# A change to a kernel

A Trainium2 kernel in raw Bass. Each change is traced through the code before it is run; then its result is given, and at the end why.

## The inputs

From the reference program:

~~~python
D_MODEL = 1024
BATCH = 1
SEQ = 256
DEPTH = 2
N_MIXERS = 2
N_META = 16
GDN_HEADS = 8
GDN_HEAD_DIM = 128
GDN_WIDTH = GDN_HEADS * GDN_HEAD_DIM
GDN_CONV = 4
CHUNK = 64
META_PAD = (-N_META) % CHUNK
SC_WIDTH = D_MODEL
SC_CONV = 3
D_FF = 2816
FFN_CONV = 3
N_LAYERS_A = (DEPTH + 1) // 2
N_LAYERS_B = DEPTH // 2
ALPHA = (2.0 * DEPTH) ** 0.25
BETA_INIT = (8.0 * DEPTH) ** -0.25
LN_EPS = 1e-5
RMS_EPS = 1e-6
L2_EPS = 1e-6
DEPTH_2 = 1
FOURIER_GROUPS = 4
FOURIER_WIDTH = D_MODEL // 2
FOURIER_GROUP_DIM = FOURIER_WIDTH // FOURIER_GROUPS
MLA_HEADS = 8
QK_NOPE_DIM = 64
QK_ROPE_DIM = 32
V_HEAD_DIM = (D_MODEL // 2) // MLA_HEADS
Q_LORA_RANK = 384
KV_LORA_RANK = 256
Q_BLOCK = 128
ROPE_THETA = 10000.0
NORM_EPS = 1e-6
N_ADA = 9
W_IN_COLS = FOURIER_WIDTH + Q_LORA_RANK + KV_LORA_RANK + QK_ROPE_DIM + 2 * D_MODEL
SPLIT_1 = FOURIER_WIDTH
SPLIT_2 = SPLIT_1 + Q_LORA_RANK
SPLIT_3 = SPLIT_2 + KV_LORA_RANK
SPLIT_4 = SPLIT_3 + QK_ROPE_DIM
_drawn_inputs = setup_inputs
def setup_inputs(seed=0):
    out = dict(first_inputs(seed))
    for name, value in second_inputs(seed + 1).items():
        if name != "x":
            out[name + "_2"] = value
    return out
def setup_inputs(seed=0):
    import zlib
    import numpy as np
    out = dict(_drawn_inputs(seed))
    spreads = {}
    factors = {'a_norm': 8.0,
     'ada_b_2': 4.644,
     'ffn1_norm_2': 8.0,
     'mix_norm_2': 8.0,
     'q_norm_2': 8.0,
     'w_q_up_2': 8.0,
     'kv_norm_2': 8.0,
     'w_kv_up_2': 4.573,
     'w_mla_out_2': 4.599,
     'ffn2_norm_2': 64.0,
     'final_norm_2': 8.847}
    for name, (base, spread) in spreads.items():
        noise = np.random.default_rng([zlib.crc32(name.encode()), seed]).standard_normal(out[name].shape)
        drawn = base * np.exp(spread * noise) if base else spread * noise
        out[name] = __import__('jax').numpy.asarray(drawn.astype(out[name].dtype))
    for name, factor in factors.items():
        out[name] = (out[name] * factor).astype(out[name].dtype)
    return out
~~~

## The kernel

This version passes the check below. Parts that the changes do not touch are left out, as marked.

~~~python
from contextlib import ExitStack
import numpy as np
import concourse.bass as bass
from concourse import mybir
F32 = mybir.dt.float32
F32R = mybir.dt.float32r
I32 = mybir.dt.int32
ALU = mybir.AluOpType
ACT = mybir.ActivationFunctionType
AX = mybir.AxisListType
P = 128
D = 1024
LINE = 64
ARENA = 1291 * LINE
KT = D // P
SEQ = 256
META = 16
TOK = SEQ + META
D_FF = 2816
FT = D_FF // P
# ... lines 21 to 25 left out
LN_EPS, RMS_EPS, L2_EPS, NORM_EPS = 1e-5, 1e-6, 1e-6, 1e-6
SM_SCALE = 96 ** -0.5
# ... lines 28 to 61 left out
N_A = 262
N_F0 = 260
N_B = 258
N_F1 = 256
SLOTS = 4
SLOT_BLOCKS = FT // 2
# ... lines 68 to 70 left out
        self.name, self.first, self.units, self.blocks = name, first, units, blocks
def plan():
    first, out = 0, []
    for name, units, blocks in [
        ("a_in", 32, KT), ("a_out", 8, KT), ("up0", 2 * FT, KT), ("down0", 16, SLOT_BLOCKS),
        ("b_cx", 16, KT), ("b_gate", 8, KT), ("b_out", 8, KT), ("up1", 2 * FT, KT), ("down1", 16, SLOT_BLOCKS),
        ("up2", 2 * FT, KT), ("down2", 16, SLOT_BLOCKS), ("mix", 48, KT),
        ("up3", 2 * FT, KT), ("down3", 16, SLOT_BLOCKS),
    ]:
# ... lines 80 to 83 left out
PH = {p.name: p for p in PHASES}
UNITS = PHASES[-1].first + PHASES[-1].units
BLOCKS_AFTER = {p.name: q.blocks for p, q in zip(PHASES, PHASES[1:])}
ADA_OPS = 9 * KT
ADA_AT = {"up0": 0, "down0": FT, "b_cx": FT + 6, "b_gate": FT + 10, "up1": FT + 14, "down1": 2 * FT + 14, "up2": 2 * FT + 20}
ADA_TILES, ADA_STEP = 6, 7
EARLY_MODS = 7 * KT
CONV_AT = {"up0": 0, "b_cx": FT, "up1": FT + KT}
GATE_AT = {"up0": 0, "up1": FT, "up2": 2 * FT, "up3": 3 * FT}
LATE_AT = {"up2": 0, "up3": FT}
Y_AT = {0: 0, 1: KT, 2: 2 * KT, 3: 3 * KT, 5: 4 * KT, 7: 5 * KT}
N_SH = SEQ + 2
HID_AT = {"up0": 0, "b_gate": FT, "up1": FT + KT, "up2": 2 * FT + KT, "up3": 3 * FT + KT}
SUMS_AT = {0: 0, 1: 7, 2: 14, 3: 21, 4: 28, 5: 36, 6: 43, 7: 51}
LN_AHEAD = 3
IDLE_PRODUCTS = {0: (3, 4), 1: (3, 4), 2: (3, 4), 3: (3, 4), 5: (3, 4), 7: (0, 0)}
SC_REST, SC_REST2, SC_VAR, SC_GUESS, SC_TMP, SC_RSTD = range(320, 344, 4)
LN_PHASES = ("a_out", "down0", "b_out", "down1")
RAW_TILES = {"a_out": 3, "down0": 2, "b_out": 3, "down1": 2}
# ... lines 103 to 108 stand in the diff
C_PAIR, C_ONE, C_DIAG = C_LEVEL, C_LEVEL + 1, C_LEVEL + TOP
N_CONST = C_LEVEL + LEVELS
_at = 0
def _place(n):
# ... lines 113 to 115 left out
V_ACONV = _place(24 * 4)
V_FCONV = _place(2 * FT * 3)
V_BCONV = _place(KT * 3)
V_LN = _place(8 * KT)
# ... lines 120 to 127 left out
V_INVF = _place(1)
V_SIGN = _place(1)
N_VEC = _at
def build(nc, io):
    ctx = ExitStack()
    with ctx:
        sem = lambda name: ctx.enter_context(nc.semaphore(name))
# ... lines 135 to 145 left out
        whi = new("whi", [P, SLOTS, SLOT_BLOCKS * P], F32R)
        wlo = new("wlo", [P, SLOTS, SLOT_BLOCKS * P], F32R)
# ... lines 148 to 150 left out
        xb = new("xb", [P, KT, TOK])
        hhi = new("hhi", [P, KT, TOK], F32R)
        hlo_at = spot[0]
        hlo = new("hlo", [P, KT, TOK], F32R)
# ... lines 155 to 157 left out
        ahi, alo = aboth[:, 0, :, :], aboth[:, 1, :, :]
        cb = new("cb", [P, D])
        rhi = new("rhi", [P, KT, TOK], F32R)
        rlo = new("rlo", [P, KT, TOK], F32R)
        scale_row = new("scale_row", [P, SEQ])
        rest_sb = new("rest_sb", [P, TOK])
        root_sb = new("root_sb", [P, TOK])
# ... lines 165 to 168 left out
        tb = new("tb", [P, 2, TOK])
        ab = new("ab", [P, 2, TOK])
        sb = new("sb", [P, 2, TOK])
        cm = new("cm", [P, N_CONST, P])
        vec = new("vec", [P, N_VEC])
        small = new("small", [P, 512])
# ... lines 175 to 223 left out
        rt = at("rt", [P, SEQ], F32, ring_at - SEQ * 4)
# ... lines 225 to 234 left out
        ps = [ctx.enter_context(nc.psum_tensor(f"ps{i}", [P, 512], F32)) for i in range(8)]
        raw_loaded = [sem(f"raw_loaded{s}") for s in range(SLOTS)]
        hi_split = sem("hi_split")
        lo_split = sem("lo_split")
        unit_done = sem("unit_done")
        tiles_read = sem("tiles_read")
# ... lines 241 to 245 left out
        f_tap, f_conv, f_gate, hid_hi, hid_ready = sem("f_tap"), sem("f_conv"), sem("f_gate"), sem("hid_hi"), sem("hid_ready")
        mean_mm, xc_ready, sq_ready, var_mm, y_ready, hf_ready = (sem(n) for n in ("mean_mm", "xc_ready", "sq_ready", "var_mm", "y_ready", "hf_ready"))
        sum_ready, guess_ready, eps_ready = sem("sum_ready"), sem("guess_ready"), sem("eps_ready")
        dve_step, act_step = sem("dve_step"), sem("act_step")
        out_ready, out_done = sem("out_ready"), sem("out_done")
        sums = sb[:, 1, :]
        v_ready, sq_sum, rest_col, rest_row, rstd_col, rstd_row = (sem(n) for n in ("v_ready", "sq_sum", "rest_col", "rest_row", "rstd_col", "rstd_row"))
# ... lines 253 to 264 left out
        mods_ready, ls_sq, lat_mm, lat_y, lat_hi, lat_ready = (sem(n) for n in ("mods_ready", "ls_sq", "lat_mm", "lat_y", "lat_hi", "lat_ready"))
        four1, pf_ready, four2, f_hi, f_ready = (sem(n) for n in ("four1", "pf_ready", "four2", "f_hi", "f_ready"))
        q_mm, q_read, k_mm, k_read, v_mm, v_read = (sem(n) for n in ("q_mm", "q_read", "k_mm", "k_read", "v_mm", "v_read"))
        rope_ready, s_mm, m_ready2, p_exp, p_ready, t_mm, t_read, o_mm, o_hi, o_ready, gates_ready, lat_v, lat_guess, late_g, late_u = (sem(n) for n in ("rope_ready", "s_mm", "m_ready2", "p_exp", "p_ready", "t_mm", "t_read", "o_mm", "o_hi", "o_ready", "gates_ready", "lat_v", "lat_guess", "late_g", "late_u"))
# ... lines 269 to 273 left out
        pre_hi, pre_lo, rows_copied, cx_scaled = (sem(n) for n in ("pre_hi", "pre_lo", "rows_copied", "cx_scaled"))
# ... lines 275 to 295 left out
        def ln_gain(i):
            return lambda m: col(V_LN + 2 * i * KT + m)
# ... lines 298 to 300 left out
        def shifts(i):
            return small[:, 3 * KT * i:3 * KT * i + KT].unsqueeze(2).to_broadcast([P, KT, 2])
# ... lines 303 to 320 left out
        def halves_at(bank, n, part=slice(0, P)):
# ... lines 322 to 324 left out
        def split_hi(act, t, s, blocks):
            if not blocks:
                return
            act.wait_ge(raw_loaded[s], t * 16 + 16)
            if not isinstance(t, int) or t:
                act.wait_ge(unit_done, t * SLOTS + (s + 1 - SLOTS))
            nc.scalar.activation(whi[:, s, 0:blocks * P], raw[:, s, 0:blocks * P], ACT.Copy).then_inc(hi_split, 1)
        def split_lo(dve, t, s, blocks):
            if not blocks:
                return
            dve.wait_ge(hi_split, t * SLOTS + (s + 1))
            nc.vector.tensor_tensor(wlo[:, s, 0:blocks * P], raw[:, s, 0:blocks * P],
                                    whi[:, s, 0:blocks * P], ALU.subtract).then_inc(lo_split, 1)
        def steps(eng, phase, body, done=0):
            t0, n = phase.first // SLOTS, phase.units // SLOTS
            after = BLOCKS_AFTER.get(phase.name, 0)
            whole = n if after == phase.blocks else n - 1
            with eng.Fori(done, whole) as i:
                body(i + t0, i, phase.blocks)
            if whole < n:
                body(n - 1 + t0, n - 1, after)
# ... lines 346 to 356 left out
        block = ctx.enter_context(nc.Block())
# ... lines 358 to 413 left out
        def _(act):
# ... lines 415 to 505 left out
            def turned_rows(f):
# ... lines 507 to 509 left out
                for j in range(n):
                    b = b0 + j
                    last = nc.scalar.activation(blocks_at(2, b, 1) if kind else ktm[:, b, :], ps[6][:, j * P:(j + 1) * P], ACT.Copy,
                                                scale=S_(2 if kind else 15)[:, b:b + 1])
# ... lines 514 to 593 left out
            def act_hidden(name, n, taps=None):
                def body(t, i, blocks):
                    for p in range(2):
                        s0, s1 = 2 * p, 2 * p + 1
                        j = i * 2 + p
                        act.wait_ge(unit_done, t * SLOTS + (s0 + 1))
                        if taps is not None:
                            c = j + CONV_AT[name]
                            nc.scalar.activation(tb[:, p, 0:n], ps[s0][:, 0:n], ACT.Copy, scale=col(j * 3 + taps)).then_inc(f_tap, 1)
                            split_hi(act, t + 1, s0, blocks)
                            act.wait_ge(f_conv, c * 2 + 2)
                            nc.scalar.activation(sb[:, p, 0:n], tb[:, p, 0:n], ACT.Silu).then_inc(f_gate, 1)
                        else:
                            nc.scalar.activation(sb[:, p, 0:n], ps[s0][:, 0:n], ACT.Silu).then_inc(f_gate, 1)
                            split_hi(act, t + 1, s0, blocks)
                        split_hi(act, t + 1, s1, blocks)
                        act.wait_ge(tiles_read, t * SLOTS + (SLOTS + s0 + 2))
                        nc.scalar.activation(ahi[:, j, 0:n], ab[:, p, 0:n], ACT.Copy).then_inc(hid_hi, 1)
                steps(act, PH[name], body)
            def act_before_ln(i, name, n):
                phase = PH[name]
                per = 2 if phase.blocks == SLOT_BLOCKS else 1
                t0, k, after = phase.first // SLOTS, phase.units // SLOTS, BLOCKS_AFTER[name]
                if name != "a_out":
                    mine(nc.scalar.activation(small[:, 314:315], eps_of(LN_EPS), ACT.Abs_reciprocal_sqrt))
                def square(m):
                    act.wait_ge(xc_ready, i * KT + m + 1)
                    if m >= 2:
                        act.wait_ge(sq_sum, i * (KT - 1) + max(2, m - 1))
                    nc.scalar.activation(ab[:, m % 2, 0:n], xb[:, m, 0:n], ACT.Square).then_inc(sq_ready, 1)
                    if i == 1:
                        if m == 0:
# ... lines 626 to 631 stand in the diff
                        square(KT - 1)
                    split_hi(act, t0 + u // SLOTS + 1, u % SLOTS, phase.blocks if u // SLOTS < k - 1 else after)
                    tiles = (u + 1) // per
                    if name == "a_out" and u == 2:
                        act.wait_ge(ld_c, 16)
                        nc.scalar.activation(cb[:], cb[:], ACT.Silu).then_inc(c_ready, 1)
# ... lines 638 to 642 left out
                            square(done)
                            done += 1
            def act_norm(i, n, eps, shift, version=None):
                g = groups_of(n)
# ... lines 647 to 653 stand in the diff
                else:
                    act.wait_ge(var_mm, i + 1)
                    nc.scalar.activation(sc(SC_GUESS, g), first_of(5, g), ACT.Abs_reciprocal_sqrt, bias=eps_of(eps)).then_inc(guess_ready, 1)
                if i == 5:
                    act.wait_ge(rstd_row, 5)
                    nc.scalar.activation(scale_row[:, :], ps[7][:, 0:SEQ], ACT.Copy).then_inc(scale_ready, 1)
                if i == 1:
                    act.wait_ge(rest_row, 2)
                    nc.scalar.activation(rest_sb[:, 0:n], ps[6][:, 0:n], ACT.Copy).then_inc(rows_copied, 1)
                    act.wait_ge(rstd_row, 2)
                    nc.scalar.activation(root_sb[:, 0:n], ps[7][:, 0:n], ACT.Copy).then_inc(rows_copied, 1)
                if version:
                    for m in range(KT):
                        if i == 5 and m == KT // 2:
                            split_hi(act, PH["mix"].first // SLOTS + 1, 0, KT)
                        if i == 1 and m >= KT // 2 and m % 2 == 0:
                            split_hi(act, PH["b_cx"].first // SLOTS + 1, m // 2 - 2, KT)
                        act.wait_ge(y_ready, Y_AT[i] + m + 1)
                        nc.scalar.activation(hhi[:, m, 0:n], xb[:, m, 0:n], ACT.Identity, bias=shift(m)).then_inc(rhs_hi, 1)
                if i == 3:
                    nc.scalar.activation(hhi[:, :, SEQ:N_SH], shifts(0), ACT.Copy)
                if i == 1:
                    for s in range(2, SLOTS):
# ... lines 677 to 682 stand in the diff
                                                 scale=a_of(0)(m)).then_inc(rhs_hi, 1)
                        nc.scalar.activation(hf[:, m, 0:n], xb[:, m, 0:n], ACT.Identity, bias=shift(m)).then_inc(hf_ready, 1)
            def act_ln(i, n, version=None):
                act_norm(i, n, LN_EPS, ln_shift(i), version)
            def act_late_norm(i, left, meanwhile=None):
                for m in left:
                    nc.scalar.activation(xb[:, m, 0:SEQ], hf[:, m, 0:SEQ], ACT.Square).then_inc(sq_ready, 1)
# ... lines 690 to 692 left out
                act.wait_ge(var_mm, i + 1)
                nc.scalar.activation(ab[:, 0, 0:SEQ], ps[5][:, 0:SEQ], ACT.Abs_reciprocal_sqrt, bias=eps_of(RMS_EPS)).then_inc(guess_ready, 1)
                mine(nc.scalar.activation(small[:, 312:313], eps_of(RMS_EPS), ACT.Silu))
            def act_hidden_late(name, split_ahead=0):
                def body(t, i, blocks, split=0):
                    for p in range(2):
                        s0, s1 = 2 * p, 2 * p + 1
                        j = i * 2 + p
                        if s0 >= split:
                            split_hi(act, t + 1, s0, blocks)
                        act.wait_ge(late_g, j + (LATE_AT[name] + 1))
                        nc.scalar.activation(sb[:, p, 0:SEQ], tb[:, p, 0:SEQ], ACT.Silu, bias=small[:, 302 + p:303 + p]).then_inc(f_gate, 1)
                        if s1 >= split:
                            split_hi(act, t + 1, s1, blocks)
# ... lines 707 to 714 stand in the diff
                        last = isinstance(j, int) and s == SLOTS - 2
                        split_hi(act, t + 1, s, blocks)
                        if not last:
                            split_hi(act, t + 1, s + 1, blocks)
                        m = j * 2 + s // 2
                        act.wait_ge(tiles_read, t * SLOTS + (SLOTS + s + 2))
                        nc.scalar.activation(sqb[:, m, 0:SEQ], hf[:, m, 0:SEQ], ACT.Square).then_inc(sq_ready, 1)
                        if name == "down2":
                            a_ = 72 + KT + m
                            nc.scalar.activation(rhi[:, m, 0:SEQ], hf[:, m, 0:SEQ], ACT.Copy,
                                                 scale=small[:, a_:a_ + 1] if isinstance(m, int) else small[:, bass.ds(m + (72 + KT), 1)]).then_inc(own_hi, 1)
                        if last:
                            split_hi(act, t + 1, s + 1, blocks)
# ... lines 728 to 748 left out
            def b_gate(t, i, blocks):
                for s in range(SLOTS):
                    split_hi(act, t + 1, s, blocks)
                    act.wait_ge(tiles_read, t * SLOTS + (SLOTS + s + 1))
                    nc.scalar.activation(ahi[:, i * SLOTS + s, 0:N_B], ab[:, s % 2, 0:N_B], ACT.Copy).then_inc(hid_hi, 1)
# ... lines 754 to 759 left out
            act_ln(3, N_F1)
            MIX = PH["mix"]
            M0 = MIX.first // SLOTS
            def mix_splits(u, k=1):
                for v in range(u, u + k):
                    nxt = v + SLOTS
                    split_hi(act, M0 + nxt // SLOTS, nxt % SLOTS, KT)
# ... lines 767 to 776 stand in the diff
            for u in range(X_GA):
                act.wait_ge(unit_done, MIX.first + u + 1)
                b_ = ps[u % SLOTS]
                if u < SLOTS:
# ... lines 781 to 784 left out
                    nc.scalar.activation(dst, dst, ACT.Identity, bias=small[rows, 290 + u:291 + u]).then_inc(mix_shifted, 1)
# ... lines 786 to 848 left out
            for h in range(HEADS + 2):
                if h < HEADS:
# ... lines 851 to 853 left out
                    for c in range(2):
                        last = nc.scalar.activation(pr[:, h % 2, c, :], ps[4 + h % 2][:, c * SEQ:(c + 1) * SEQ], ACT.Exp,
                                                    scale=SM_SCALE, bias=small[:, 112 + 2 * h + c:113 + 2 * h + c],
# ... lines 857 to 898 left out
        def _(dve):
            mine = Steps(dve, dve_step)
            def step(instruction):
                mine(instruction)
                mine.after()
# ... lines 904 to 923 left out
            def conv(u, s):
                t_ = tb[:, s % 2, :]
# ... lines 926 to 1001 left out
            def gate_products(g):
                b0, n = GROUPS[g]
                of = lambda x: x[:, b0:b0 + n, :].rearrange("p b t -> p (b t)")
                kk, kq, scale = gate_places(g)
# ... lines 1006 to 1128 left out
            def dve_residual(norm, name, n, off):
                phase = PH[name]
                per = 2 if phase.blocks == SLOT_BLOCKS else 1
                t0, k, after, raw_tiles = phase.first // SLOTS, phase.units // SLOTS, BLOCKS_AFTER[name], RAW_TILES[name]
                shift, squares = tb[:, 0, 0:n], sb[:, 0, 0:n]
                x_of = lambda m: xb[:, m, 0:n]
# ... lines 1135 to 1137 left out
                def sum_up(m):
# ... lines 1139 to 1141 left out
                    if m > 1:
                        dve.wait_ge(sum_ready, SUMS_AT[norm] + m)
                    nc.vector.tensor_tensor(sums[:, 0:n], x_of(0) if m == 1 else sums[:, 0:n], x_of(m), ALU.add).then_inc(sum_ready, 2 if m == 1 else 1)
                def square_up(m):
                    dve.wait_ge(sq_ready, norm * KT + m + 1)
                    if m > 1:
                        dve.wait_ge(sq_sum, norm * (KT - 1) + m)
                    if m:
                        nc.vector.tensor_tensor(squares, ab[:, 0, 0:n] if m == 1 else squares, ab[:, m % 2, 0:n], ALU.add).then_inc(sq_sum, 2 if m == 1 else 1)
                    if norm == 1:
                        if m == 0:
                            dve.wait_ge(pre_hi, 2)
# ... lines 1154 to 1159 stand in the diff
                def centre_residual(m):
                    step(nc.vector.scalar_tensor_tensor(h_of(m), h_of(m), ALPHA, shift, ALU.mult, ALU.subtract))
                squared = 0
                for m in range(KT):
# ... lines 1164 to 1167 left out
                    bank = ps[(u - per + 1) % SLOTS][:, 0:n]
# ... lines 1169 to 1208 left out
                    if m == raw_tiles - 1:
                        dve.wait_ge(mean_mm, 2 * norm + 1)
# ... lines 1211 to 1213 left out
                        for j in range(raw_tiles):
                            if j == raw_tiles - 1:
                                dve.wait_ge(sum_ready, SUMS_AT[norm] + raw_tiles)
                                step(nc.vector.scalar_tensor_tensor(sums[:, 0:n], shift, -float(raw_tiles), sums[:, 0:n], ALU.mult, ALU.add))
                            nc.vector.tensor_tensor(x_of(j), x_of(j), shift, ALU.subtract).then_inc(xc_ready, 1)
                        centre_residual(m + 1)
                    while m >= raw_tiles and squared <= m:
# ... lines 1221 to 1227 stand in the diff
                    for p in range(2):
                        s0, s1 = 2 * p, 2 * p + 1
                        j = i * 2 + p
                        if taps is not None:
                            c = j + CONV_AT[name]
                            dve.wait_ge(f_tap, c + 1)
                            nc.vector.scalar_tensor_tensor(tb[:, p, 0:n], ps[s0][:, 1:n + 1], col(j * 3 + (taps + 1)),
                                                           tb[:, p, 0:n], ALU.mult, ALU.add).then_inc(f_conv, 1)
                            dve.wait_ge(f_conv, c * 2 + 1)
                            nc.vector.scalar_tensor_tensor(tb[:, p, 0:n], ps[s0][:, 2:n + 2], col(j * 3 + (taps + 2)),
                                                           tb[:, p, 0:n], ALU.mult, ALU.add).then_inc(f_conv, 1)
                        split_lo(dve, t + 1, s0, blocks)
                        dve.wait_ge(f_gate, j + (GATE_AT[name] + 1))
                        dve.wait_ge(unit_done, t * SLOTS + (s1 + 1))
                        off = 0 if taps is None else 2
                        nc.vector.tensor_tensor(ab[:, p, 0:n], sb[:, p, 0:n], ps[s1][:, off:off + n], ALU.mult).then_inc(tiles_read, 2)
                        if name in ADA_AT:
                            dve_ada(i * 2 + (ADA_AT[name] + p), p)
                        dve.wait_ge(hid_hi, j + (HID_AT[name] + 1))
                        nc.vector.tensor_tensor(alo[:, j, 0:n], ab[:, p, 0:n], ahi[:, j, 0:n], ALU.subtract).then_inc(hid_ready, 1)
                        split_lo(dve, t + 1, s1, blocks)
                steps(dve, PH[name], body)
            def dve_norm(i, n, src, eps, gain, shift, version=None, dst=None, meanwhile=None, between=None, amid=None):
# ... lines 1251 to 1322 left out
            rest_of_splits = dve_residual(0, "a_out", N_A, TOK - N_A)
# ... lines 1324 to 1326 left out
            rest_of_splits = dve_residual(1, "down0", N_F0, N_A - N_F0)
# ... lines 1328 to 1385 left out
            rest_of_splits = dve_residual(2, "b_out", N_B, N_F0 - N_B)
            dve_ln(2, N_B, "ln2", splits=rest_of_splits)
            dve_hidden("up1", N_F1, V_FCONV + FT * 3)
            def modulation(g0, g1, norms, gate):
                dve.wait_ge(ada_done, g1)
                step(nc.vector.tensor_tensor(small[:, g0:g1], small[:, 440 + g0:440 + g1], vec[:, V_ADAB + g0:V_ADAB + g1], ALU.add))
                for i in norms:
                    step(nc.vector.scalar_tensor_tensor(small[:, 72 + KT * i:80 + KT * i], small[:, (3 * i + 1) * KT:(3 * i + 2) * KT], 1.0,
                                                        vec[:, V_NORM + KT * i:V_NORM + KT * (i + 1)], ALU.add, ALU.mult))
                step(nc.vector.tensor_scalar(small[:, gate * KT:(gate + 1) * KT], small[:, gate * KT:(gate + 1) * KT], 0.5, None, ALU.mult))
            modulation(0, EARLY_MODS, (0, 1), 2)
# ... lines 1397 to 1405 stand in the diff
                for v in range(u, u + k):
                    nxt = v + SLOTS
                    split_lo(dve, M0 + nxt // SLOTS, nxt % SLOTS, KT)
            def gated_residual(t, i, blocks, per, gate, squares):
# ... lines 1410 to 1432 left out
            def down_squares(name, gate, norm):
                phase = PH[name]
                t0, k, after = phase.first // SLOTS, phase.units // SLOTS, BLOCKS_AFTER.get(name, 0)
# ... lines 1436 to 1460 left out
            def low_parts(which, version, m):
                dve.wait_ge(rhs_hi, RHS_AT[version] + m + 1)
                if m == 0:
                    nc.vector.tensor_tensor(hlo[:, :, SEQ:N_SH], shifts(which), hhi[:, :, SEQ:N_SH], ALU.subtract)
                nc.vector.scalar_tensor_tensor(hlo[:, m, 0:SEQ], hf[:, m, 0:SEQ], a_of(which)(m), hhi[:, m, 0:SEQ],
                                               ALU.mult, ALU.subtract).then_inc(rhs_ready, 1)
            def dve_late_norm(i):
                dve.wait_ge(guess_ready, i + 1)
                v_, y_, t_ = tb[:, 0, 0:SEQ], ab[:, 0, 0:SEQ], sb[:, 0, 0:SEQ]
# ... lines 1470 to 1486 stand in the diff
                        dve.wait_ge(f_gate, j + (GATE_AT[name] + 1))
# ... lines 1488 to 1503 stand in the diff
                    for p in range(2):
                        dve_ada(i * 2 + (ADA_AT[name] - 2 * ADA_STEP + p), p)
                steps(dve, PH[name], body_and_ada if spare else body, ADA_STEP if spare else 0)
            for m in range(KT):
# ... lines 1508 to 1513 stand in the diff
            add_pairs(0, 2, KT // 2)
# ... lines 1515 to 1523 stand in the diff
                b_ = ps[u % SLOTS]
                rows, dst = (slice(64, 96), krot[64:96, :]) if u == 0 else (slice(0, P), lat[:, u - X_LAT, :])
                nc.vector.tensor_copy(small[:, 290 + u:291 + u], b_[:, SEQ:SEQ + 1])
                nc.vector.tensor_tensor(dst, b_[rows, 0:SEQ], scale_row[rows, :], ALU.mult).then_inc(mix_scaled, 1)
# ... lines 1528 to 1531 left out
            rest_of_splits = down_squares("down2", 2, 5)
# ... lines 1533 to 1706 left out
        def _(pe):
            def unit(t, s, blocks, n, rhi, rlo, out=None, first=True, last=True, k0=0, k_wait=None, spare=False):
                pe.wait_ge(lo_split, t * SLOTS + (s + 1))
                if first and not spare:
                    pe.wait_ge(tiles_read, t * SLOTS + (s + 1))
                out = ps[s][:, 0:n] if out is None else out
                for k in range(blocks):
                    if k_wait is not None:
                        k_wait(k)
                    w = slice(k * P, (k + 1) * P)
                    nc.tensor.matmul(out, whi[:, s, w], rhi(k0 + k), start=first and k == 0, stop=False)
                    nc.tensor.matmul(out, whi[:, s, w], rlo(k0 + k), start=False, stop=False)
                    ins = nc.tensor.matmul(out, wlo[:, s, w], rhi(k0 + k), start=False, stop=last and k == blocks - 1)
                ins.then_inc(unit_done, 1)
# ... lines 1721 to 1742 left out
            def stream(phase, n, version=None, norm=None):
                t0 = phase.first // SLOTS
                if version:
                    first_step(t0, n, version, norm)
                done = 1 if version else 0
                if norm == 4:
                    for s in range(SLOTS):
                        unit(t0 + 1, s, KT, n, lambda k: hhi[:, k, 0:n], lambda k: hlo[:, k, 0:n],
                             out=ps[6 + s][:, 0:n] if s < 2 else None, spare=s < 2)
                    done = 2
                with pe.Fori(t0 + done, t0 + phase.units // SLOTS) as t:
                    for s in range(SLOTS):
                        unit(t, s, KT, n, lambda k: hhi[:, k, 0:n], lambda k: hlo[:, k, 0:n])
# ... lines 1756 to 2009 left out
            for g in (4, 0, 1, 2, 3):
                spread(ps[[7, 4, 5, 6, 0][g]], *GROUPS[g], 12).then_inc(mm_gb, 1)
            def down(name, n, norm=None):
                t0 = PH[name].first // SLOTS
# ... lines 2014 to 2020 stand in the diff
                    both = ps[s - s % 2][:, 0:2 * SEQ]
                    pe.wait_ge(lo_split, t * SLOTS + (s + 1))
                    if s % 2 == 0:
                        pe.wait_ge(tiles_read, t * SLOTS + (s + 1))
                    k_wait = also or (wait_for(h0, range(FT)) if s < 2 else None)
# ... lines 2026 to 2033 left out
                def half(t, s, also=None, last_tile=False):
# ... lines 2035 to 2037 left out
                    h0 = SLOT_BLOCKS * (s % 2)
# ... lines 2039 to 2054 left out
                        keep_busy(IDLE_PRODUCTS[norm][1])
                    return
                for u in range(PH[name].units):
                    half(t0 + u // SLOTS, u % SLOTS, (lambda k: squares_mm(norm, n) if k == SLOT_BLOCKS - 1 else None) if u == PH[name].units - 1 else None,
# ... lines 2059 to 2065 stand in the diff
                nc.tensor.matmul(ps[5][:, 0:n], cm[:, C_MEAN, :], sums[:, 0:n], start=True, stop=True).then_inc(var_mm, 1)
            def norm_sums(i, n):
                pe.wait_ge(sq_ready, i * KT + KT)
                columns(5, sqb[:, KT - 1, :], n, False, True).then_inc(var_mm, 1)
            def norm_row(i, n):
                row(7, SC_RSTD, n, rstd_col, {5: 5, 7: 6}[i]).then_inc(rstd_row, 1)
            def seven_squares_mm(i, n):
                pe.wait_ge(sum_ready, SUMS_AT[i] + KT - 1)
                columns(5, sums, n, True, False)
            def columns(bank, x, n, start, stop):
                for j in range(groups_of(n)):
                    last = nc.tensor.matmul(ps[bank][:, j * P:(j + 1) * P], x[:, group(n, j)], cm[:, C_MEAN, :],
                                            start=start and j == 0, stop=stop and j == groups_of(n) - 1)
                return last
            def row(bank, at_, n, ready, count):
                pe.wait_ge(ready, count)
                for j in range(groups_of(n)):
                    last = nc.tensor.transpose(ps[bank][:, group(n, j)], sc(at_ + j, 1).to_broadcast([P, P]), ident)
                return last
# ... lines 2085 to 2112 left out
            def b_cx_steps(t):
                n = N_F0 + 2
                def block(s, w, r, k, bank, cols, start=False, stop=False):
                    return nc.tensor.matmul(ps[bank][:, 0:cols], w[:, s, k * P:(k + 1) * P], r[:, k, 0:cols], start=start, stop=stop)
# ... lines 2117 to 2178 left out
                for u in range(2 * SLOTS - 1, 3 * SLOTS):
                    s, bank = u % SLOTS, u if u < 2 * SLOTS else u % SLOTS
# ... lines 2181 to 2193 left out
            t0 = PH["a_out"].first // SLOTS
# ... lines 2195 to 2205 left out
            t0 = PH["b_out"].first // SLOTS
            def b_out_k(u):
                def k_wait(k):
                    if u == 0:
                        pe.wait_ge(hid_ready, HID_AT["b_gate"] + k + 1)
# ... lines 2211 to 2213 left out
            for u in range(2 * SLOTS):
                unit(t0 + u // SLOTS, u % SLOTS, KT, N_B, lambda k: ahi[:, k, 0:N_B], lambda k: alo[:, k, 0:N_B], k_wait=b_out_k(u))
            last_tile_mm(2, N_B)
            stream(PH["up1"], N_B, "ln2")
# ... lines 2218 to 2224 stand in the diff
                    return nc.tensor.matmul(ps[s][:, 0:N_SH], whi[:, s, k * P:(k + 1) * P], rhi[:, k, 0:N_SH], start=k == 0, stop=False)
                def low_weights(s, k, stop=False):
                    return nc.tensor.matmul(ps[s][:, 0:N_SH], wlo[:, s, k * P:(k + 1) * P], rhi[:, k, 0:N_SH], start=False, stop=stop)
                def low_input(s, k, stop=False):
                    return nc.tensor.matmul(ps[s][:, 0:N_SH], whi[:, s, k * P:(k + 1) * P], rlo[:, k, 0:N_SH], start=False, stop=stop)
                for k in range(KT + 2):
                    if k < KT:
                        pe.wait_ge(own_hi, k + 2)
                        for s in range(2):
                            if k == 0:
                                pe.wait_ge(lo_split, t * SLOTS + s + 1)
# ... lines 2236 to 2483 left out
    vec = np.zeros((P, N_VEC), np.float32)
# ... lines 2485 to 2537 left out
    f["vec"][64:96, V_INVF] = np.tile(inv.astype(np.float32), 2)
# ... lines 2539 to 2553 left out
~~~

## The check

Each version is built for the chip and then run in the instruction-level simulator with its race detector on. The run must end, and the outputs must be finite and agree with the reference within bounds. A version can fail by a data race, a semaphore race, a deadlock, NaN or inf, wrong values, a read of memory that it has not written, or a refusal by the build. The simulator fills memory that was never written with NaN and refuses most reads of bytes that still belong to an earlier tile.

## Change 1, to the kernel above

~~~diff
--- before.py
+++ after.py
@@ -103,6 +103,8 @@
 SHIFT_TILES = 2
 LO_AT = {2: 0, 8: KT - 1}
 SHIFT_A = 96
+PRE3, GA, OWN_N, OWN_C = 13, 208, SEQ + 4, 240
+UP2_BANKS = (0, 1, 2, 3, 4, 0, 1, 6, 2, 3, 7, 4)
 X_LAT, X_UF, X_GA, X_Q, X_K, X_V, X_GB, X_GC, X_FO, X_MO, X_OUT = 1, 6, 10, 14, 17, 19, 20, 28, 32, 36, 40
 RHS_AT = {"x": 0, "gdn": 8, "ln0": 16, "ln1": 24, "ln2": 32, "rms0": 40, "rms1": 48, "rms2": 56}
 C_IDENT, C_MEAN, C_ONES, C_CAUSAL, C_CAUSAL_META, C_SAME_META, C_LEVEL = range(7)
@@ -626,6 +628,13 @@
                             nc.scalar.activation(rhi[:, :, n], ln_rows(1)[0], ACT.Copy, scale=-1.0).then_inc(pre_hi, 1)
                             nc.scalar.activation(rhi[:, :, n + 1], ln_rows(1)[1], ACT.Copy).then_inc(pre_hi, 1)
                         nc.scalar.activation(rhi[:, m, 0:n], xb[:, m, 0:n], ACT.Copy, scale=ln_gain(1)(m)).then_inc(pre_hi, 1)
+                    if i == 3:
+                        if m == 0:
+                            act.wait_ge(mods_ready, 2)
+                            nc.scalar.activation(rhi[:, :, SEQ], small[:, GA:GA + KT], ACT.Copy, scale=-1.0).then_inc(pre_hi, 1)
+                            nc.scalar.activation(rhi[:, :, SEQ + 1], small[:, SHIFT_A:SHIFT_A + KT], ACT.Copy, scale=-0.5).then_inc(pre_hi, 1)
+                            nc.scalar.activation(rhi[:, :, SEQ + 2:OWN_N], shifts(0), ACT.Copy).then_inc(pre_hi, 1)
+                        nc.scalar.activation(rhi[:, m, 0:n], xb[:, m, 0:n], ACT.Copy, scale=small[:, GA + m:GA + m + 1]).then_inc(pre_hi, 1)
                 done = 0
                 for u in range(phase.units):
                     if u == phase.units - 1:
@@ -647,7 +656,7 @@
                 if i < 4:
                     act.wait_ge(v_ready, i + 1)
                     if i == 3:
-                        act.wait_ge(mods_ready, 1)
+                        act.wait_ge(mods_ready, 2)
                     nc.scalar.activation(sc(SC_GUESS, g), sc(SC_VAR, g), ACT.Abs_reciprocal_sqrt).then_inc(guess_ready, 1)
                     if i in (0, 2):
                         mine(nc.scalar.activation(small[:, 312:313], eps_of(eps), ACT.Silu))
@@ -677,6 +686,8 @@
                         split_hi(act, PH["b_cx"].first // SLOTS + 1, s, KT)
                 if i < 4:
                     for m in range(KT):
+                        if i == 3 and m == 5:
+                            split_hi(act, PH["up2"].first // SLOTS + 1, 0, KT)
                         act.wait_ge(y_ready, Y_AT[i] + m + 1)
                         if i == 3:
                             nc.scalar.activation(hhi[:, m, 0:n], xb[:, m, 0:n], ACT.Identity, bias=small[:, SHIFT_A + m:SHIFT_A + m + 1],
@@ -707,8 +718,8 @@
                         act.wait_ge(late_u, j + (LATE_AT[name] + 1))
                         nc.scalar.activation(ahi[:, j, 0:SEQ], ab[:, p, 0:SEQ], ACT.Copy).then_inc(hid_hi, 1)
                 if split_ahead:
-                    body(PH[name].first // SLOTS, 0, KT, split_ahead)
-                steps(act, PH[name], body, 1 if split_ahead else 0)
+                    body(PH[name].first // SLOTS + 1, 1, KT, 2)
+                steps(act, PH[name], body, 2 if split_ahead else 0)
             def act_down_squares(name, i):
                 def body(t, j, blocks):
                     for s in range(0, SLOTS, 2):
@@ -767,10 +778,20 @@
             act.wait_ge(hf_ready, 4 * KT)
             T_UP2 = PH["up2"].first // SLOTS
             def next_two():
-                for s in range(2):
+                for s in range(2, SLOTS):
                     split_hi(act, T_UP2 + 1, s, KT)
+            split_hi(act, T_UP2 + 1, 1, KT)
             act_late_norm(4, range(KT), next_two)
-            act_hidden_late("up2", 2)
+            def first_tiles():
+                for q, (p, bias) in enumerate(((1, 303), (0, OWN_C + 2))):
+                    j = p
+                    act.wait_ge(late_g, q + (LATE_AT["up2"] + 1))
+                    nc.scalar.activation(sb[:, p, 0:SEQ], tb[:, p, 0:SEQ], ACT.Silu, bias=small[:, bias:bias + 1]).then_inc(f_gate, 1)
+                    split_hi(act, T_UP2 + 2, q, KT)
+                    act.wait_ge(late_u, q + (LATE_AT["up2"] + 1))
+                    nc.scalar.activation(ahi[:, j, 0:SEQ], ab[:, p, 0:SEQ], ACT.Copy).then_inc(hid_hi, 1)
+            first_tiles()
+            act_hidden_late("up2", 1)
             nc.scalar.activation(rhi[:, :, SEQ:N_SH], shifts(1), ACT.Copy).then_inc(own_hi, 1)
             act_down_squares("down2", 5)
             act_norm(5, SEQ, RMS_EPS, sh_of(1), "rms1")
@@ -1154,6 +1175,18 @@
                             nc.vector.scalar_tensor_tensor(rlo[:, :, n], ln_rows(1)[0], -1.0, rhi[:, :, n], ALU.mult, ALU.subtract).then_inc(pre_lo, 1)
                             nc.vector.tensor_tensor(rlo[:, :, n + 1], ln_rows(1)[1], rhi[:, :, n + 1], ALU.subtract).then_inc(pre_lo, 1)
                         pre_low(m)
+                    if norm == 3:
+                        if m == 0:
+                            dve.wait_ge(pre_hi, PRE3)
+                            nc.vector.scalar_tensor_tensor(rlo[:, :, SEQ], small[:, GA:GA + KT], -1.0, rhi[:, :, SEQ], ALU.mult, ALU.subtract).then_inc(pre_lo, 1)
+                            nc.vector.scalar_tensor_tensor(rlo[:, :, SEQ + 1], small[:, SHIFT_A:SHIFT_A + KT], -0.5, rhi[:, :, SEQ + 1],
+                                                           ALU.mult, ALU.subtract).then_inc(pre_lo, 1)
+                            nc.vector.tensor_tensor(rlo[:, :, SEQ + 2:OWN_N], shifts(0), rhi[:, :, SEQ + 2:OWN_N], ALU.subtract).then_inc(pre_lo, 1)
+                        pre_low3(m)
+                def pre_low3(m):
+                    dve.wait_ge(pre_hi, PRE3 + m + 1)
+                    nc.vector.scalar_tensor_tensor(rlo[:, m, 0:n], x_of(m), small[:, GA + m:GA + m + 1], rhi[:, m, 0:n],
+                                                   ALU.mult, ALU.subtract).then_inc(pre_lo, 1)
                 def pre_low(m):
                     dve.wait_ge(pre_hi, m + 3)
                     nc.vector.scalar_tensor_tensor(rlo[:, m, 0:n], x_of(m), ln_gain(1)(m), rhi[:, m, 0:n], ALU.mult, ALU.subtract).then_inc(pre_lo, 1)
@@ -1221,7 +1254,7 @@
                         square_up(squared)
                         squared += 1
                 nc.vector.memset(small[:, 310:311], 0.0).then_inc(tiles_read, per)
-                between = {1: lambda: pre_low(KT - 1)}.get(norm)
+                between = {1: lambda: pre_low(KT - 1), 3: lambda: pre_low3(KT - 1)}.get(norm)
                 return lambda: lo_of(phase.units - 1), (lambda: lo_of(phase.units - 2)) if per == 1 else between
             def dve_hidden(name, n, taps=None):
                 def body(t, i, blocks):
@@ -1397,9 +1430,11 @@
             mine(nc.vector.tensor_scalar(small[:, 72 + KT:72 + 2 * KT], small[:, 72 + KT:72 + 2 * KT], -0.5, None, ALU.mult))
             nc.vector.tensor_tensor(small[:, SHIFT_A:SHIFT_A + KT], small[:, 72:72 + KT], vec[:, V_LN + 7 * KT:V_LN + 8 * KT],
                                     ALU.mult).then_inc(mods_ready, 1)
-            dve.wait_ge(mods_ready, 1)
+            nc.vector.tensor_tensor(small[:, GA:GA + KT], small[:, 72:72 + KT], vec[:, V_LN + 6 * KT:V_LN + 7 * KT],
+                                    ALU.mult).then_inc(mods_ready, 1)
+            dve.wait_ge(mods_ready, 2)
             rest_of_splits = dve_residual(3, "down1", N_F1, N_B - N_F1)
-            dve_norm(3, N_F1, xb, LN_EPS, ln_gain(3), None)
+            dve_norm(3, N_F1, xb, LN_EPS, ln_gain(3), None, between=rest_of_splits[1])
             MIX = PH["mix"]
             M0 = MIX.first // SLOTS
             def mix_splits(u, k=1):
@@ -1470,17 +1505,44 @@
                 step(nc.vector.tensor_tensor(t_, y_, y_, ALU.mult))
                 step(nc.vector.scalar_tensor_tensor(v_, ps[5][:, 0:SEQ], NORM_EPS, t_, ALU.add, ALU.mult))
                 step(nc.vector.scalar_tensor_tensor(rt[:], v_, 3.0, y_, ALU.subtract, ALU.mult))
+            T_UP2 = PH["up2"].first // SLOTS
+            own = (rest_sb[:, 0:SEQ], root_sb[:, 0:SEQ])
+            def own_col(u, c):
+                return small[:, OWN_C + 4 * u + c:OWN_C + 4 * u + c + 1]
+            def own_unit(u):
+                dve.wait_ge(unit_done, T_UP2 * SLOTS + u + 1)
+                step(nc.vector.tensor_copy(small[:, OWN_C + 4 * u:OWN_C + 4 * u + 4], ps[u][:, SEQ:OWN_N]))
+                step(nc.vector.tensor_scalar(own[u], ps[6][:, 0:SEQ], own_col(u, 0), None, ALU.mult))
+                step(nc.vector.tensor_tensor(own[u], own[u], ps[u][:, 0:SEQ], ALU.add))
+                return nc.vector.scalar_tensor_tensor(own[u], own[u], -0.5, ps[7][:, 0:SEQ], ALU.mult, ALU.mult)
+            def finish_tile(q, p, shift):
+                dve.wait_ge(f_gate, q + (GATE_AT["up2"] + 1))
+                nc.vector.scalar_tensor_tensor(ab[:, p, 0:SEQ], ab[:, p, 0:SEQ], shift, sb[:, p, 0:SEQ], ALU.add, ALU.mult).then_inc(late_u, 1)
+                dve.wait_ge(hid_hi, q + (HID_AT["up2"] + 1))
+                nc.vector.tensor_tensor(alo[:, p, 0:SEQ], ab[:, p, 0:SEQ], ahi[:, p, 0:SEQ], ALU.subtract).then_inc(hid_ready, 1)
+            def second_tile(t):
+                dve.wait_ge(unit_done, t * SLOTS + 4)
+                nc.vector.tensor_copy(small[:, 303:304], ps[2][:, SEQ:SEQ + 1])
+                nc.vector.scalar_tensor_tensor(tb[:, 1, 0:SEQ], ps[2][:, 0:SEQ], -0.5, rt[:], ALU.mult, ALU.mult).then_inc(late_g, 1)
+                nc.vector.tensor_copy(small[:, 305:306], ps[3][:, SEQ:SEQ + 1])
+                nc.vector.scalar_tensor_tensor(ab[:, 1, 0:SEQ], ps[3][:, 0:SEQ], -0.5, rt[:], ALU.mult, ALU.mult).then_inc(tiles_read, 2)
+                split_lo(dve, t + 1, 3, KT)
+                dve.wait_ge(tiles_read, t * SLOTS + 2 * SLOTS)
+                finish_tile(0, 1, small[:, 305:306])
+            def first_tile():
+                nc.vector.scalar_tensor_tensor(tb[:, 0, 0:SEQ], own[0], own_col(0, 1), rt[:], ALU.add, ALU.mult).then_inc(late_g, 1)
+                step(nc.vector.scalar_tensor_tensor(ab[:, 0, 0:SEQ], own[1], own_col(1, 1), rt[:], ALU.add, ALU.mult))
+                finish_tile(1, 0, own_col(1, 2))
             def dve_hidden_late(name, spare=None):
                 def body(t, i, blocks, banks=ps, one_split=False):
                     for p in range(2):
                         s0, s1 = 2 * p, 2 * p + 1
                         b0, b1 = banks[s0], banks[s1]
-                        ahead = one_split and p == 0
                         j = i * 2 + p
                         dve.wait_ge(unit_done, t * SLOTS + (s0 + 1))
                         nc.vector.tensor_copy(small[:, 302 + p:303 + p], b0[:, SEQ:SEQ + 1])
                         nc.vector.scalar_tensor_tensor(tb[:, p, 0:SEQ], b0[:, 0:SEQ], -0.5, rt[:], ALU.mult, ALU.mult).then_inc(late_g, 1)
-                        split_lo(dve, t + 1, s1 if ahead else s0, blocks)
+                        split_lo(dve, t + 1, 2 + p if one_split else s0, blocks)
                         dve.wait_ge(unit_done, t * SLOTS + (s1 + 1))
                         nc.vector.tensor_copy(small[:, 304 + p:305 + p], b1[:, SEQ:SEQ + 1])
                         nc.vector.scalar_tensor_tensor(ab[:, p, 0:SEQ], b1[:, 0:SEQ], -0.5, rt[:], ALU.mult, ALU.mult).then_inc(tiles_read, 2)
@@ -1488,16 +1550,19 @@
                         dve.wait_ge(tiles_read, t * SLOTS + (SLOTS + s1 + 1))
                         nc.vector.scalar_tensor_tensor(ab[:, p, 0:SEQ], ab[:, p, 0:SEQ], small[:, 304 + p:305 + p], sb[:, p, 0:SEQ],
                                                        ALU.add, ALU.mult).then_inc(late_u, 1)
-                        if not ahead:
+                        if not one_split:
                             split_lo(dve, t + 1, s1, blocks)
                         dve.wait_ge(hid_hi, j + (HID_AT[name] + 1))
                         nc.vector.tensor_tensor(alo[:, j, 0:SEQ], ab[:, p, 0:SEQ], ahi[:, j, 0:SEQ], ALU.subtract).then_inc(hid_ready, 1)
                 t0 = PH[name].first // SLOTS
                 if spare:
-                    body(t0, 0, KT, one_split=True)
-                    body(t0 + 1, 1, KT, banks=[*spare, ps[2], ps[3]])
-                if spare:
-                    with dve.Fori(2, ADA_STEP) as i:
+                    second_tile(t0)
+                    split_lo(dve, t0 + 2, 0, KT)
+                    first_tile()
+                    split_lo(dve, t0 + 2, 1, KT)
+                    body(t0 + 1, 1, KT, banks=[ps[b] for b in UP2_BANKS[4:8]], one_split=True)
+                    body(t0 + 2, 2, KT, banks=[ps[b] for b in UP2_BANKS[8:12]])
+                    with dve.Fori(3, ADA_STEP) as i:
                         body(i + t0, i, KT)
                 def body_and_ada(t, i, blocks):
                     body(t, i, blocks)
@@ -1508,6 +1573,10 @@
                 dve.wait_ge(hf_ready, 3 * KT + m + 1)
                 low_parts(0, "rms0", m)
             rest_of_splits[0]()
+            split_lo(dve, T_UP2 + 1, 0, KT)
+            step(own_unit(0))
+            own_unit(1).then_inc(tiles_read, 2)
+            split_lo(dve, T_UP2 + 1, 1, KT)
             def add_pairs(to, more, ready):
                 dve.wait_ge(sq_ready, 4 * KT + ready)
                 step(nc.vector.tensor_tensor(xb[:, to:to + 2, 0:SEQ], xb[:, to:to + 2, 0:SEQ], xb[:, more:more + 2, 0:SEQ], ALU.add))
@@ -1515,9 +1584,9 @@
             add_pairs(4, 6, KT)
             add_pairs(0, 4, KT)
             nc.vector.tensor_tensor(sums[:, 0:SEQ], xb[:, 0, 0:SEQ], xb[:, 1, 0:SEQ], ALU.add).then_inc(sum_ready, KT)
-            split_lo(dve, PH["up2"].first // SLOTS + 1, 0, KT)
+            split_lo(dve, T_UP2 + 1, 2, KT)
             dve_late_norm(4)
-            dve_hidden_late("up2", (ps[6], ps[7]))
+            dve_hidden_late("up2", True)
             modulation(EARLY_MODS, ADA_OPS, (2,), 8)
             def scale_unit(u):
                 dve.wait_ge(unit_done, MIX.first + u + 1)
@@ -2014,7 +2083,7 @@
                 def wait_for(h0, upto):
                     def k_wait(k):
                         if h0 + k in upto:
-                            pe.wait_ge(hid_ready, HID_AT[name.replace("down", "up")] + h0 + k + 1)
+                            pe.wait_ge(hid_ready, HID_AT[name.replace("down", "up")] + max(h0 + k + 1, 2 if name == "down2" else 1))
                     return k_wait
                 def wide_half(t, s, also=None):
                     h0 = SLOT_BLOCKS * (s % 2)
@@ -2059,7 +2128,7 @@
                          last_tile=u >= PH[name].units - 2)
                     if u == SLOTS:
                         shift_mm(norm, n)
-                if norm != 1:
+                if norm not in (1, 3):
                     last_tile_mm(norm, n)
             def pe_norm(i, n):
                 pe.wait_ge(sum_ready, SUMS_AT[i] + KT)
@@ -2218,7 +2287,75 @@
             down("down1", N_F1, norm=3)
             MIX = PH["mix"]
             M0 = MIX.first // SLOTS
-            stream(PH["up2"], N_SH, "rms0", norm=4)
+            def up2_steps(t):
+                def block(s, w, r, k, bank, cols, start=False, stop=False):
+                    return nc.tensor.matmul(ps[bank][:, 0:cols], w[:, s, k * P:(k + 1) * P], r[:, k, 0:cols], start=start, stop=stop)
+                G0 = t * SLOTS
+                pe.wait_ge(xc_ready, 3 * KT + 1)
+                pe.wait_ge(sum_ready, SUMS_AT[3] + KT - 1)
+                columns(4, sums, N_F1, True, False)
+                for k in range(KT):
+                    pe.wait_ge(pre_hi, PRE3 + k + 1)
+                    for s in range(2):
+                        if k == 0:
+                            pe.wait_ge(lo_split, G0 + s + 1)
+                            pe.wait_ge(tiles_read, G0 + s + 1)
+                        block(s, whi, rhi, k, s, OWN_N, start=k == 0)
+                        block(s, wlo, rhi, k, s, OWN_N)
+                    if k == 0:
+                        pe.wait_ge(xc_ready, 4 * KT)
+                        columns(4, xb[:, KT - 1, :], N_F1, False, True).then_inc(mean_mm, 1)
+                    if k == 1:
+                        pe.wait_ge(sq_ready, 4 * KT)
+                        columns(5, ab[:, (KT - 1) % 2, :], N_F1, False, True).then_inc(var_mm, 1)
+                    if k == 3:
+                        row(6, SC_REST, N_F1, rest_col, 4).then_inc(rest_row, 1)
+                    if k == 6:
+                        row(7, SC_RSTD, N_F1, rstd_col, 4).then_inc(rstd_row, 1)
+                for s in range(2):
+                    for k in range(KT):
+                        if s == 0:
+                            pe.wait_ge(pre_lo, PRE3 + k + 1)
+                        last = block(s, whi, rlo, k, s, OWN_N, stop=k == KT - 1)
+                    last.then_inc(unit_done, 1)
+                pe.wait_ge(lo_split, G0 + 3)
+                pe.wait_ge(hi_split, G0 + 4)
+                pe.wait_ge(tiles_read, G0 + 4)
+                for k in range(KT):
+                    pe.wait_ge(rhs_hi, RHS_AT["rms0"] + k + 1)
+                    block(2, whi, hhi, k, 2, N_SH, start=k == 0)
+                    block(2, wlo, hhi, k, 2, N_SH)
+                    block(3, whi, hhi, k, 3, N_SH, start=k == 0)
+                for s in range(2, SLOTS):
+                    for k in range(KT):
+                        if s == 2:
+                            pe.wait_ge(rhs_ready, RHS_AT["rms0"] + k + 1)
+                        last = block(s, whi, hlo, k, s, N_SH, stop=s == 2 and k == KT - 1)
+                    if s == 3:
+                        pe.wait_ge(lo_split, G0 + 4)
+                        for k in range(KT):
+                            last = block(s, wlo, hhi, k, s, N_SH, stop=k == KT - 1)
+                    last.then_inc(unit_done, 1)
+                bank_free = {5: G0 + 6, 8: G0 + 8, 11: G0 + 10}
+                for u in range(SLOTS, 3 * SLOTS):
+                    s, bank = u % SLOTS, UP2_BANKS[u]
+                    pe.wait_ge(hi_split, G0 + u + 1)
+                    if u in bank_free:
+                        pe.wait_ge(tiles_read, bank_free[u])
+                    for k in range(KT):
+                        if u == 6 and k == 2:
+                            pe_norm(4, SEQ)
+                        block(s, whi, hhi, k, bank, N_SH, start=k == 0)
+                    for k in range(KT):
+                        block(s, whi, hlo, k, bank, N_SH)
+                    pe.wait_ge(lo_split, G0 + u + 1)
+                    for k in range(KT):
+                        last = block(s, wlo, hhi, k, bank, N_SH, stop=k == KT - 1)
+                    last.then_inc(unit_done, 1)
+                with pe.Fori(t + 3, t + PH["up2"].units // SLOTS) as t_:
+                    for s in range(SLOTS):
+                        unit(t_, s, KT, N_SH, lambda k: hhi[:, k, 0:N_SH], lambda k: hlo[:, k, 0:N_SH])
+            up2_steps(PH["up2"].first // SLOTS)
             down("down2", SEQ, norm=5)
             def own_step(t):
                 def hi(s, k):
~~~

### Trace

1. The hunks in order.
 - Constants: PRE3=13, GA=208, OWN_N=260, OWN_C=240, UP2_BANKS.
 - ACT `act_before_ln`, i==3: writes `rhi` (columns 256..259 and tiles), three plus eight `pre_hi`.
 - ACT `act_norm`: `mods_ready` 2; a `split_hi` of (T_UP2+1, 0) at m==5.
 - ACT `act_hidden_late`: first body is now `(T+1, 1, KT, 2)`, steps from 2.
 - ACT main: split (T+1, 1), `next_two` over slots 2 and 3, `first_tiles` with splits (T+2, 0) and (T+2, 1).
 - DVE `dve_residual`: `rlo`, `pre_lo`, `pre_low3`, `between`.
 - DVE: GA product, second `mods_ready`.
 - DVE: `own_unit`, `second_tile`, `first_tile`; the late body splits slot `2 + p` when `one_split`.
 - DVE main: splits (T+1, 0..2), own units with `tiles_read` +2.
 - PE: `down` waits at least 2 for down2; `last_tile_mm` dropped for norm 3; `up2_steps` replaces `stream`.
 G0 below is T_UP2 * 4.

2. Do the `pre_hi` and `pre_lo` counts fit? Norm 1 gives 2 + 8 = 10 of each. Norm 3 adds 3 column writes, making 13 = PRE3, then one per tile to 21. PE waits PRE3+k+1, that is 14..21, for both. `rhi[:, :, SEQ + 2:OWN_N]` ends at column 260 of 272. The printed counts agree.

3. Who writes GA and SHIFT_A before ACT reads them? DVE writes both with `mods_ready` increments, and ACT waits for 2. EARLY_MODS is 56 while down1's own operations start at 2*22+14 = 58, so DVE reaches these writes before down1's residual. Closed. Whether an unseen line uses small[208:216] or small[240:248] cannot be settled here.

4. Is xb overwritten by norm 3 while the pre-copy is still reading it? ACT's copy of tile m raises `pre_hi` to PRE3+m+1, and `pre_low3(m)` on DVE waits for that. Tile 7 goes through `between`, as norm 1's tile 7 does. The placement inside `dve_norm` is left out; nothing printed contradicts it.

5. Mean and variance: the dropped `last_tile_mm` gave `mean_mm` and `var_mm`. `up2_steps` waits `sum_ready` 21+7 = 28 and sums seven tiles into ps4. It adds `xb[:, 7]` after `xc_ready` 32, and closes ps5 with `ab[:, 1]` after `sq_ready` 32. One increment of each semaphore remains. Rows go to ps6 and ps7 at k=3 and k=6.

6. Bank reuse. `tiles_read` is G0+4 after down1, G0+6 after `own_unit(1)`, G0+8 after `second_tile`, G0+10 after tile 2.
 - Unit 5 on bank 0 waits G0+6; this also covers unit 6 on bank 1, unit 7 on bank 6 and unit 10 on bank 7, because PE waits in order.
 - Unit 8 on bank 2 waits G0+8, which also covers unit 9 on bank 3.
 - Unit 11 on bank 4 waits G0+10, after unit 4 was read.
 - The loop's first unit waits G0+13, met at G0+14 after units 8 and 9 are read.
 The banks close.

7. Operands of `own_unit`: each instruction has at most one PSUM tensor: ps[u], then ps6, then ps[u], then ps7. The Trainium skill's PSUM page allows one PSUM input for a VectorE instruction, so these are legal. The result W·GA·(xc − rest)·(−0.5·rstd), plus column 1 (−0.5·W·SHIFT_A), times rt is consistent with the −0.5·rt used for other tiles.

8. hi_split order, on ACT. Down1's phase ends with slots 0..3 of T: G0+4.
 - (T+1, 0) at m==5 waits unit_done G0+1; count G0+5.
 - (T+1, 1) waits G0+2; count G0+6.
 - `next_two` gives G0+8.
 - `first_tiles` q=0 splits (T+2, 0): G0+9. q=1 splits (T+2, 1): G0+10.
 Unit 0 finishes on `pre_lo` alone, so the wait at m==5 does not loop back on ACT.

9. First two tiles on DVE. `split_lo(T+1, 0)`, own units and `split_lo(T+1, 1)` come before the pair sums. PE calls `pe_norm(4)` in unit 6, after `hi_split` G0+7, and waits `sum_ready` 36, which DVE raises without needing unit 6. `second_tile` issues `late_g` 1, splits (T+1, 3), and finishes with `late_u` 1. `split_lo(t0 + 2, 0)` waits `hi_split` G0+9, issued by ACT in q=0 once unit 4 is done. `first_tile` gives `late_g` 2 and `late_u` 2; `split_lo(t0 + 2, 1)` waits G0+10, issued in q=1. Both sides come out of this with `hi_split` at G0+10 and `late_u` at 2.

10. Tile 2, DVE: `body(t0 + 1, 1, KT, banks=..., one_split=True)`, p=0, j=2. It copies, raises `late_g` to 3, then runs `split_lo(dve, t + 1, 2 + p if one_split else s0, blocks)`: slot 2 of T+2. Inside, `dve.wait_ge(hi_split, t * SLOTS + (s + 1))` is (T+2)*4+3 = G0+11. The instruction raising `late_u` to 3 stands after this.

11. Tile 2, ACT: `body(PH[name].first // SLOTS + 1, 1, KT, 2)`, p=0, s0=0, s1=1. `if s0 >= split` is 0 >= 2, false. ACT waits `late_g` 3, writes sb and raises `f_gate`. `if s1 >= split` is 1 >= 2, false. The next line is `act.wait_ge(late_u, j + (LATE_AT[name] + 1))` with j=2 and LATE_AT 0: it needs 3. The first split of (T+2, 2) comes at p=1, behind this wait.

12. Can anything else release either side? `hi_split` is incremented by `split_hi` on ACT, which stands at G0+10 and is blocked. `late_u` comes from `finish_tile` (twice) and this body; DVE is blocked before the third. An extra unseen split in `act_late_norm` would break the slot counts of step 8. The earlier version's p=0 took `s1` = 1 of the next step, which `next_two` had already split; the new p=0 asks for slot 2, which is not split yet. DVE waits on ACT's split, and ACT waits on DVE's `late_u`.

13. PE at that moment: units up to 9 can finish; unit 10 waits `hi_split` G0+11 and stops too. No PE progress feeds ACT's wait or DVE's.

14. `max(h0 + k + 1, 2 ...)` in down2 covers the swapped order of tiles 0 and 1 (`hid_ready` 2 means both), though it is never reached.

15. Weighing: counts, banks and operands before this point close on the printed lines. The cycle in steps 10 to 12 depends on no timing, only on program order in two queues, so it should occur on every schedule. The forecast is a hang in up2's third hidden tile, between DVE at `hi_split` G0+11 and ACT at `late_u` 3.

Verdict before the run: it deadlocks (chance of passing: 4 in 100).

### Result

The version deadlocked.

~~~text
DeadlockException: Deadlock detected!
simulate(): machine quiescent with 44 timeline(s) still parked — deadlock:
  core 0 I-11083: parked on SemWait { wait: SyncWait { sync_type: semaphore, id: 104, ant_name: Some("hi_split"), wait_mode: sem_ge_imm, wait_value: Some(203), wait_reg: None }, receive_overhead_ns: 29 }
  core 0 I-111
~~~

## Trying a fix

Steps 10 to 12 found it: `up2` starts at unit 192, so the message's `hi_split` wait for 203 is their G0+11. The second line is cut at `I-111`. ACT must split slot 2 before waiting `late_u` 3; slot 3 already follows `late_g` 4.

~~~diff
--- before.py
+++ after.py
@@ -719,5 +719,5 @@
                         nc.scalar.activation(ahi[:, j, 0:SEQ], ab[:, p, 0:SEQ], ACT.Copy).then_inc(hid_hi, 1)
                 if split_ahead:
-                    body(PH[name].first // SLOTS + 1, 1, KT, 2)
+                    body(PH[name].first // SLOTS + 1, 1, KT, 3)
                 steps(act, PH[name], body, 2 if split_ahead else 0)
             def act_down_squares(name, i):
@@ -792,4 +792,5 @@
                     nc.scalar.activation(ahi[:, j, 0:SEQ], ab[:, p, 0:SEQ], ACT.Copy).then_inc(hid_hi, 1)
             first_tiles()
+            split_hi(act, T_UP2 + 2, 2, KT)
             act_hidden_late("up2", 1)
             nc.scalar.activation(rhi[:, :, SEQ:N_SH], shifts(1), ACT.Copy).then_inc(own_hi, 1)
~~~

The moved split waits for `unit_done` 199, which needs `lo_split` 199, raised before `dve_late_norm(4)`. It gives `hi_split` 203 before ACT waits for `late_u` 3. Slot 3 then gives 204 after `late_g` 4, before `late_u` 4, so order and total stay. Bank waits close on paper. Left-out uses of `small`, raw loads, and later races or wrong values that the hang hid remain the risk. Chance of passing: 77 in 100.

The patched version failed with a data race.

~~~text
RaceCondition: Single-core race (core 0)
WRITE(ab_66) without proper synchronization with prior op READ(ab_66) which is DVE instruction #1113, but this WRITE is only synchronized with DVE instructions through #1112.
Prior Instruction I-5266 : DVE TensorTensor wait:S[hid_hi]>=54 out=[dt.float32r@aboth_57_set+5984:[[11968, 128], [1, 256]]] in=[dt.float32@ab_66_set:[[544, 128], [1, 256]], dt.float32r@aboth_57_set:[[11968, 128], [1, 256]]] op=AluOpType.subtract  update:S[hid_ready]++1
[cut]
~~~

### A second try, on top of the first

The first fault is gone: the run passes the `hi_split` wait for 203, and a race that the hang hid shows. The prior READ waits for `hid_hi` 54 = 1 + 52 + 1 and writes offset 5984 = 22 * 272, tile 0 of `alo`: the subtract of `finish_tile(1, 0, ...)`, number 1113. The WRITE's instruction is cut; it is likely tile 2's product into `ab[:, 0, 0:SEQ]`. The change runs tile 1 before tile 0, so two `p` = 0 tiles are adjacent. Every DVE wait between them, `hi_split` 203 included, reaches back only to `late_u` 2, number 1112. In the usual order the other tile's own `tiles_read` wait covers the read. A wait for that subtract's own `hid_ready`, 52 + 2 = 54, must precede the body.

~~~diff
--- before.py
+++ after.py
@@ -1562,4 +1562,5 @@
                     first_tile()
                     split_lo(dve, t0 + 2, 1, KT)
+                    dve.wait_ge(hid_ready, HID_AT["up2"] + 2)
                     body(t0 + 1, 1, KT, banks=[ps[b] for b in UP2_BANKS[4:8]], one_split=True)
                     body(t0 + 2, 2, KT, banks=[ps[b] for b in UP2_BANKS[8:12]])
~~~

Both increments of `hid_ready` stand before the wait in DVE's own program, so it always ends, and tile 2's increment comes after it. Tile 3's write of `ab[:, 1, 0:SEQ]` is covered by tile 2's `tiles_read` wait, and the loop keeps the old alternation. No count changes. A later race or wrong values, hidden until now, and clashes in left-out lines over `small` remain possible. Chance of passing: 75 in 100.

The patched version passed the check.

The run confirms that both faults are gone and, off-chip, that the outputs agree. The patch cures them. "ACT must split slot 2" is too strong: DVE could defer its low split. "reaches back only to `late_u` 2" holds as a limit: `hi_split` 203 reaches `late_u` 2, and `hi_split` 202 reaches no further than `late_g` 2. The race message is cut before it names the writer. Tile 2's product is the next write into `ab[:, 0, 0:SEQ]` in the printed DVE code, and the pass with one added wait before it bears that reading out. "must precede the body" is also too strong: the `hid_ready` wait may stand directly before the `ab` write. Where it stands, it also orders tile 2's `tb` product behind the subtract, which the race does not ask for.

## Why change 1 failed

The rule for the first fault comes from the code: an engine queue cannot pass its own unmet wait. The Trainium skill's debugging page names unsatisfiable semaphore waits as a hang cause, so a chip would hang too; not run there. Before the change, the first body asked at `p` = 0 for a slot already split.

For the second, the check wants a rewrite of a buffer ordered behind its last read, also within DVE. Before the change `p` alternated, so the other tile's own `tiles_read` wait stood between the last read of a half of `ab` and its next write.

The trace in hindsight. The forecast of a deadlock was right. Steps 10 to 12 decided it and hold, and step 13 correctly puts PE's unit 10 at the same value.

Step 3 left open the unseen uses of the `small` columns and step 4 the placement inside `dve_norm`. The patched version passed with both as the change left them. Step 12 excludes an extra split inside the left-out lines of `act_late_norm` by the slot counts, and the printed 203 agrees with that.

Step 8's "on `pre_lo` alone" leaves out the `rest_col` and `rstd_col` waits, which stand earlier in PE's program. Its conclusion holds: ACT raises its guess before the loop that contains the wait at `m == 5`, and the runs got past that wait.

Step 14's "never reached" fits the failing version; the patched version reaches that wait. No second fault was named. Step 9 follows the semaphores of the two exchanged tiles but does not ask whether tile 0's last read of `ab` is ordered before tile 2's write, and step 15 claims closure only for counts, banks and operands.

To carry over. When a change moves which weight slots one engine splits during a tile, place each slot's high and low split beside the handshakes of the same tile on both queues, and check that no low split waits for a high split standing behind a wait that the low side must still satisfy. When it also reorders tiles that share double buffers, check for each buffer that a wait still orders its last read before its next write, within one engine as well.
